# A change to a kernel

A Trainium2 kernel in raw Bass. Each change is traced through the code before it is run; then its result is given, and at the end why.

## The inputs

From the reference program:

~~~python
D_MODEL = 1024
BATCH = 1
SEQ = 1024
DEPTH = 1
N_META = 16
D_MIX = D_MODEL
EPS = 1e-6
N_ATTN_HEADS = 8
ATTN_HEAD_DIM = 64
D_ATTN = N_ATTN_HEADS * ATTN_HEAD_DIM
Q_RANK = 256
KV_RANK = 128
N_IDX_HEADS = 4
IDX_DIM = 64
TOPK_MAX = 256
Q_BLOCK = 128
N_REL_BUCKETS = 32
REL_MAX_DIST = 128
N_GDN_HEADS = 4
GDN_HEAD_DIM = 128
D_GDN = N_GDN_HEADS * GDN_HEAD_DIM
CONV_WIDTH = 4
CHUNK = 64
IN_PROJ_SPLITS = (Q_RANK, KV_RANK, IDX_DIM, N_IDX_HEADS, D_ATTN, D_GDN, D_GDN, D_GDN, D_GDN, N_GDN_HEADS, N_GDN_HEADS)
D_IN_PROJ = Q_RANK + KV_RANK + IDX_DIM + N_IDX_HEADS + D_ATTN + 4 * D_GDN + 2 * N_GDN_HEADS
kernel_name = "hybrid_dsa_gdn_parallel_heads"
_drawn_inputs = setup_inputs
def setup_inputs(seed: int = 0) -> dict:
    key = jax.random.key(seed)
    ks = jax.random.split(key, 20)
    nrm = jax.random.normal
    x = nrm(ks[0], (BATCH, SEQ, D_MODEL), jnp.float32)
    meta_tokens = nrm(ks[1], (N_META, D_MODEL), jnp.float32)
    rel_bias_table = 0.5 * nrm(ks[2], (N_REL_BUCKETS, N_ATTN_HEADS), jnp.float32)
    norm_gain = 1.0 + 0.02 * nrm(ks[3], (DEPTH, D_MODEL), jnp.float32)
    w_in = nrm(ks[4], (DEPTH, D_MODEL, D_IN_PROJ), jnp.float32) * D_MODEL ** -0.5
    cq_norm_gain = 1.0 + 0.02 * nrm(ks[5], (DEPTH, Q_RANK), jnp.float32)
    ckv_norm_gain = 1.0 + 0.02 * nrm(ks[6], (DEPTH, KV_RANK), jnp.float32)
    w_uq = nrm(ks[7], (DEPTH, Q_RANK, D_ATTN), jnp.float32) * Q_RANK ** -0.5
    w_ukv = nrm(ks[8], (DEPTH, KV_RANK, 2 * D_ATTN), jnp.float32) * KV_RANK ** -0.5
    w_q_idx = nrm(ks[9], (DEPTH, Q_RANK, N_IDX_HEADS * IDX_DIM), jnp.float32) * Q_RANK ** -0.5
    q_norm_gain = 1.0 + 0.02 * nrm(ks[10], (DEPTH, ATTN_HEAD_DIM), jnp.float32)
    k_norm_gain = 1.0 + 0.02 * nrm(ks[11], (DEPTH, ATTN_HEAD_DIM), jnp.float32)
    conv_w = nrm(ks[12], (DEPTH, CONV_WIDTH, 3 * D_GDN), jnp.float32) * CONV_WIDTH ** -0.5
    a_log = jnp.log(jax.random.uniform(ks[13], (DEPTH, N_GDN_HEADS), jnp.float32, minval=1.0, maxval=16.0))
    dt = jnp.exp(jax.random.uniform(ks[14], (DEPTH, N_GDN_HEADS), jnp.float32,
                                    minval=math.log(1e-3), maxval=math.log(1e-1)))
    dt_bias = dt + jnp.log(-jnp.expm1(-dt))
    gdn_norm_gain = 1.0 + 0.02 * nrm(ks[15], (DEPTH, GDN_HEAD_DIM), jnp.float32)
    w_out = nrm(ks[16], (DEPTH, D_MIX, D_MODEL), jnp.float32) * D_MIX ** -0.5
    return {"x": x, "meta_tokens": meta_tokens, "rel_bias_table": rel_bias_table, "norm_gain": norm_gain,
            "w_in": w_in, "cq_norm_gain": cq_norm_gain, "ckv_norm_gain": ckv_norm_gain, "w_uq": w_uq,
            "w_ukv": w_ukv, "w_q_idx": w_q_idx, "q_norm_gain": q_norm_gain, "k_norm_gain": k_norm_gain,
            "conv_w": conv_w, "a_log": a_log, "dt_bias": dt_bias, "gdn_norm_gain": gdn_norm_gain,
            "w_out": w_out}
def setup_inputs(seed=0):
    import zlib
    import numpy as np
    out = dict(_drawn_inputs(seed))
    spreads = {}
    factors = {'rel_bias_table': 3.254,
     'norm_gain': 4.288,
     'cq_norm_gain': 8.0,
     'ckv_norm_gain': 8.0,
     'q_norm_gain': 8.0,
     'k_norm_gain': 8.0,
     'gdn_norm_gain': 7.46}
    for name, (base, spread) in spreads.items():
        noise = np.random.default_rng([zlib.crc32(name.encode()), seed]).standard_normal(out[name].shape)
        drawn = base * np.exp(spread * noise) if base else spread * noise
        out[name] = __import__('jax').numpy.asarray(drawn.astype(out[name].dtype))
    for name, factor in factors.items():
        out[name] = (out[name] * factor).astype(out[name].dtype)
    return out
~~~

## The kernel

This version passes the check below. Parts that the changes do not touch are left out, as marked.

~~~python
import math
from contextlib import ExitStack
import concourse.bass as bass
import numpy as np
from concourse import mybir
F32 = mybir.dt.float32
BF16 = mybir.dt.bfloat16
I32 = mybir.dt.int32
ALU = mybir.AluOpType
ACT = mybir.ActivationFunctionType
AX = mybir.AxisListType
D, SEQ, META, EPS = 1024, 1024, 16, 1e-6
T = META + SEQ
HA, DA = 8, 64
HG, DG = 4, 128
# ... lines 16 to 19 left out
NT = NB + 1
ROWS = [META] + [128] * NB
OFF = [0] + [META + 128 * i for i in range(NB)]
KEYS = [META + 128 * (i + 1) for i in range(NB)]
SC0 = [sum(KEYS[:i]) for i in range(NB + 1)]
KD = D // 128
NA = 460
CHUNKS = [(0, 272), (272, 656), (656, 1040)]
FILL = -1.0e30
LOWEST = -3.0e38
MASKED = -1.5e38
TOPBITS = 32
N_REL = 32
SKEW = 383
def rel_onehot():
    dist = np.arange(SKEW, dtype=np.int32)[::-1] - 127
    n = np.maximum(dist, 0)
    nf = np.maximum(n, 1).astype(np.float32)
    large = 16 + (np.log(nf / 16) / math.log(128 / 16) * 16).astype(np.int32)
    bucket = np.where(n < 16, n, np.minimum(large, 31))
    out = np.zeros((N_REL, SKEW), np.float32)
    out[bucket, np.arange(SKEW)] += 1.0
# ... lines 42 to 72 stand in the diff
    if stage[0] == "x":
        return [stage]
    return {"rb": [f"{g}{h}" for g in ("ga", "gq") for h in range(4)] + (["eq"] if t else []), "w": ["w"],
            "os": ["so0", "so1", "so2", "so3", "ln", "ro"] if t else []}.get(stage, [])
def pool_steps(t, stage):
    ls = levels(t)
    if stage == "kk":
        return [f"m{l}" for l in ls[:2]]
    if stage[0] == "x":
        k = ls.index(int(stage[1:])) + 2
        return [f"m{ls[k]}"] if k < len(ls) else []
    return {"rb": ["qd"], "w": ["zg"]}.get(stage, []) if t else []
class Steps:
    def __init__(self, order, steps):
        self.value = {}
        for t, stage in order:
            for name in steps(t, stage):
                assert (t, name) not in self.value
                self.value[t, name] = len(self.value) + 1
    def __call__(self, t, name):
        return self.value[t, name]
def hybrid(nc, x, meta, rel, norm_gain, w_in, g_cq, g_ckv, w_uq, w_ukv, w_qi, g_qn, g_kn, conv_w, a_log,
           dt_bias, g_gdn, w_out, onehot, out):
    ctx = ExitStack()
    with ctx:
# ... lines 98 to 110 left out
        class Area:
            def __init__(self, ap):
                self.ap, self.at = ap, 0
            def take(self, *shape):
                n = int(np.prod(shape))
                v = self.ap[:, self.at:self.at + n]
                self.at += n
                assert self.at <= self.ap.shape[1], (self.at, self.ap.shape)
# ... lines 119 to 124 left out
        wslot = areaW[:, :].rearrange("p (s k n) -> p s k n", s=2, k=KD)
# ... lines 126 to 153 left out
        def blocks(n):
            return [free.pop(0).rearrange("p (h t) -> p h t", h=HG) for _ in range(n)]
        a = Area(areaQ[:, 0:5632])
        del free[0:11]
        zG, ygdn, yT, yA, xres = a.take(2, 512), a.take(2, 512), a.take(4, 128), a.take(2, 4, 128), a.take(2, D)
        kdec, bv, TTf, wT, qd, aq = (blocks(4) for _ in range(6))
        kbe, AT, ATm0, ATm1, Tf, Xf = (blocks(2) for _ in range(6))
        ATm = [ATm0, ATm1]
        compact = [free.pop(0) for _ in range(2)]
        TTc, Tc, Xc = ([b[:, 128 * j:128 * j + 128].rearrange("p (h t) -> p h t", h=HG) for b in compact]
                       for j in range(3))
        vnew, S = blocks(2)
# ... lines 166 to 172 left out
        t1, t2 = a.take(NT, 8), a.take(NT, 8)
# ... lines 174 to 179 left out
        ident, triu, ones = s.take(128), s.take(128), s.take(128)
        maskS, maskI = s.take(128), s.take(128)
        ic, negc1 = s.take(32), s.take(32)
# ... lines 183 to 187 left out
        alog, dtb = s.take(HG), s.take(HG)
# ... lines 189 to 204 left out
        ps = ctx.enter_context(nc.psum_tensor("ps", [128, 8, 512], F32))
# ... lines 206 to 234 left out
        g_pe, g_dve, g_act, g_pool = sem("gdn_pe"), sem("gdn_dve"), sem("gdn_act"), sem("gdn_pool")
        s_zg, s_yc, s_xr, s_out = ([sem(f"{n}{i}") for i in range(2)] for n in ("zg_in", "oa_in", "xres_in", "y_out"))
        ORDER = stage_order()
        PE, DV, AC, PO = (Steps(ORDER, f) for f in (pe_steps, dve_steps, act_steps, pool_steps))
        N_CONST, N_DCONST, N_PAR = 22, 3, 16 * 12
        def tok(t):
            return slice(OFF[t], OFF[t] + ROWS[t])
        def per_head(ap, n, width=128, heads=HG):
            return ap.unsqueeze(2).broadcast_to([n, heads, width])
        def all_heads(ap, n, width=128, heads=HG):
            return ap.unsqueeze(1).broadcast_to([n, heads, width])
# ... lines 246 to 255 left out
        GRP = [(p, tiles) for p in range(NP) for tiles in tiles_of(p // HP)]
        G0 = [sum(len(tiles_of(q // HP)) for q in range(p)) for p in range(NP + 1)]
        SQP = 13
        def ring_steps():
            by_step, nxt = [], 0
            for st in range(NP + LAG):
# ... lines 262 to 266 left out
                if st >= LAG:
                    p = st - LAG
                    for k in range(G0[p], G0[p + 1]):
                        now.append(("turn", k, "DA"[nxt % 2]))
# ... lines 271 to 277 left out
        AT_RING = {e[:2]: c for c, e in enumerate(FLAT)}
        def ring_read(c):
            who = FLAT[c][2]
            return (s_rd if who == "D" else s_ra), sum(e[2] == who for e in FLAT[:c + 1])
        def ring_bank(c):
            return 5 + c % 3
        def copy_group(copy, k):
            p, tiles = GRP[k]
            src = ps[:, ring_bank(AT_RING["turn", k]), :].rearrange("p (k t) -> p k t", k=4)
            nf, m = sum(kt > 0 for _, kt in tiles), len(tiles)
# ... lines 288 to 310 left out
        def _(sp):
# ... lines 312 to 320 left out
            for k in range(KD):
                sp.dma_start(wslot[:, 0, k, 0:452], wv[:, k, 0:452]).then_inc(s_w[0], 16)
                sp.dma_start(wslot[:, 0, k, 452:460], wv[:, k, 3012:3020]).then_inc(s_w[0], 16)
# ... lines 324 to 328 left out
            def load_group(g):
# ... lines 330 to 335 left out
                sp.dma_start(wslot[:, g % 2, :, :], src).then_inc(s_w[g % 2], 16)
# ... lines 337 to 342 left out
            def store_z(g, u):
                n = (g - 1) * NB + u
                sp.wait_ge(s_ze, n + 1)
                if g == 1:
                    m, cc = u // 2, u % 2
                    sp.dma_start(za_d[4 * cc:4 * cc + 4, :, m, :].rearrange("b p t -> p b t"),
# ... lines 349 to 378 left out
            def store(t):
                u = t - 1
                sp.wait_ge(g_dve, DV(t, "out"))
# ... lines 382 to 395 left out
        def _(pool):
# ... lines 397 to 418 left out
            link(nc.gpsimd.memset(ident, 0.0))
            link(sel(out=ident, in_=ident, compare_op=ALU.not_equal, fill=1.0, base=0, pattern=[[-1, 128]],
# ... lines 421 to 423 left out
            link(sel(out=triu, in_=ones, compare_op=ALU.is_ge, fill=0.0, base=0, pattern=[[1, 128]],
                     channel_multiplier=-1))
            link(nc.gpsimd.memset(maskS, 0.0))
            link(sel(out=maskI, in_=maskS, compare_op=ALU.is_ge, fill=FILL, base=0, pattern=[[1, 128]],
                     channel_multiplier=-1))
            link(sel(out=maskS, in_=maskS, compare_op=ALU.is_gt, fill=FILL, base=0, pattern=[[1, 128]],
                     channel_multiplier=-1))
            for n, l in enumerate(LEVELS):
                m = masks[:, n, :].rearrange("p (b f) -> p b f", f=2 * l)
                link(sel(out=m, in_=ones.rearrange("p (b f) -> p b f", f=2 * l), compare_op=ALU.is_ge, fill=0.0,
                         base=0, pattern=[[-2 * l, 128 // (2 * l)], [0, 2 * l]], channel_multiplier=1))
                link(sel(out=m, in_=m, compare_op=ALU.is_ge, fill=0.0, base=l - 1,
                         pattern=[[2 * l, 128 // (2 * l)], [0, 2 * l]], channel_multiplier=-1))
            m = masks[:, 6, :].rearrange("p (b f) -> p b f", f=32)
            link(sel(out=m, in_=ones.rearrange("p (b f) -> p b f", f=32), compare_op=ALU.is_ge, fill=0.0, base=0,
# ... lines 439 to 450 left out
            for m in range(CONV_POOL):
                pool.wait_ge(s_tap, m + 1)
                for k in range(2 * (CONV - 1)):
# ... lines 454 to 457 left out
                    nc.gpsimd.tensor_tensor(sums, sums, prod, ALU.add).then_inc(s_cvP, 1)
# ... lines 459 to 466 left out
            for p in range(NP):
# ... lines 468 to 471 left out
                for par in range(2):
                    nc.gpsimd.tensor_tensor(mbn[:, 2 * (p % 2) + par, 0:near],
                                            scores[:, SC0[i + 1] - near:SC0[i + 1]],
                                            bias[:, 2 * g + par, 256 - near:256], ALU.add).then_inc(s_mbn, 1)
# ... lines 476 to 490 left out
            for t, stage in ORDER:
# ... lines 492 to 496 left out
                if stage == "kk":
                    pool.wait_ge(g_dve, DV(t, "at"))
                    if t >= 2:
                        pool.wait_ge(g_pe, PE(t - 2, f"x{levels(t - 2)[-1]}"))
                    mask(t, 0)
                    mask(t, 1)
                if stage[0] == "x":
                    k = levels(t).index(int(stage[1:]))
                    if k + 2 < len(levels(t)):
                        pool.wait_ge(g_pe, PE(t, stage))
                        mask(t, k + 2)
                if stage == "w" and t:
# ... lines 509 to 511 left out
                    nc.gpsimd.tensor_tensor(z4, z4, all_heads(ggd, 128), ALU.mult).then_inc(g_pool, 1)
        @block.scalar
        def _(act):
# ... lines 515 to 642 left out
            for step in range(NP + LAG):
# ... lines 644 to 662 left out
                if step == SQP + NT + 3:
                    act.wait_ge(s_gd, G_CB)
                    glink(A(skbe, rv1, ACT.Exp))
                    glink(A(skd, t2[:, :, 0:4], ACT.Exp))
                    glink(A(beta, lnb, ACT.Exp))
                    glink(A(cd, tot, ACT.Exp))
            def heads(b):
                return ps[:, b, :].rearrange("p (h t) -> p h t", h=HG)
            for t, stage in ORDER:
                n, s_, r_ = ROWS[t], t % 2, t % 4
                if stage == "rb":
                    for name, buf in (("ga", AT[s_]), ("gq", aq[r_])):
                        act.wait_ge(g_dve, DV(t, name))
                        for h in range(HG):
                            A(buf[0:n, h, 0:n], buf[0:n, h, 0:n], ACT.Exp, bias=cb[0:n, t, h:h + 1]).then_inc(g_act, 1)
                    if t:
                        if t >= 5:
                            act.wait_ge(g_pe, PE(t - 4, "o"))
                        A(qd[r_], heads(2 * s_ + 1), ACT.Exp).then_inc(g_act, 1)
                if stage[0] == "x":
                    act.wait_ge(g_pe, PE(t, stage))
                    if int(stage[1:]) <= 16:
                        nc.scalar.copy(Xc[s_], ps[:, 2 * s_, 0:128].rearrange("p (h t) -> p h t", h=HG)).then_inc(g_act, 1)
                    else:
                        nc.scalar.copy(Xf[s_], heads(2 * s_)).then_inc(g_act, 1)
                if stage == "w":
                    act.wait_ge(g_pe, PE(t, "w"))
                    if t >= 5:
                        act.wait_ge(g_pe, PE(t - 4, "v"))
                    nc.scalar.copy(wT[r_][:, :, 0:n], heads(2 * s_)[:, :, 0:n]).then_inc(g_act, 1)
                if stage == "os" and t:
                    act.wait_ge(g_pe, PE(t, "o"))
                    if t > 1:
                        act.wait_ge(g_dve, DV(t - 1, "y"))
                    for h in range(HG):
# ... lines 698 to 704 left out
        def _(dve):
# ... lines 706 to 718 left out
            def h_turned(t):
                n = ROWS[t]
                for b in range(2):
                    dve.wait_ge(s_xT, 2 * t + b + 1)
                    bank = ps[:, 2 * (t % 2) + b, :].rearrange("p (k t) -> p k t", k=4)[:, :, 0:n]
                    V.tensor_tensor(hT[:, 4 * b:4 * b + 4, tok(t)], bank, per_head(gain[:, 4 * b:4 * b + 4], 128, n, 4),
# ... lines 725 to 759 left out
            glink(V.tensor_tensor(t2[:, :, 4:8], ba[:, :, 4:8], all_heads(dtb, 128, 4, NT), ALU.add))
            glink(V.tensor_scalar(t2[:, :, 0:4], ba[:, :, 0:4], -1.0, None, ALU.mult))
            glink(V.tensor_scalar(t1, t2, -1.0, None, ALU.mult))
            glink(V.tensor_tensor(t1, t1, t2, ALU.max))
            glink(V.tensor_scalar(t2, t2, 0.0, None, ALU.max))
            assert g[0] == G_ABS
            dve.wait_ge(s_ga, 3)
            glink(V.tensor_tensor(t1, t1, t2, ALU.add))
            glink(V.tensor_scalar(lnb, t1[:, :, 0:4], -1.0, None, ALU.mult))
            glink(V.scalar_tensor_tensor(gg, t1[:, :, 4:8], -1.0, all_heads(alog, 128, 4, NT), ALU.mult, ALU.mult))
            assert g[0] == G_GG
            dve.wait_ge(s_const, N_CONST)
            glink(V.memset(ic, 0.0))
            for b in range(4):
                rows = slice(32 * b, 32 * b + 32)
                glink(V.tensor_copy(ic[rows], ident[rows, 32 * b:32 * b + 32]))
            for n, l in enumerate(LEVELS):
                m = masks[:, n, :].rearrange("p (b c f) -> p b c f", c=2, f=l)
                glink(V.memset(m[:, :, 0, :], 0.0))
            glink(V.memset(negc1, 0.0))
            V.tensor_scalar(negc1.rearrange("p (b c) -> p b c", c=2)[:, :, 1],
                            ic.rearrange("p (b c) -> p b c", c=2)[:, :, 0], -1.0, None, ALU.mult)
            dve.wait_ge(s_gp, 1)
            p1 = ps[:, 5, 0:8 * NT].rearrange("p (c t h) -> p c t h", c=2, h=4)
            V.tensor_copy(dec, p1[:, 0])
            glink(V.tensor_copy(tot, p1[:, 1]))
            assert g[0] == G_DEC, g
            for n in range(HI * (NB - 1)):
# ... lines 788 to 793 left out
                else:
                    dve.wait_ge(s_acc, n)
                    V.scalar_tensor_tensor(sc, R[:, n % 2, 0:KEYS[i]], widx[:, i + 1, h:h + 1], sc, ALU.mult,
                                           ALU.add).then_inc(s_acc, 1)
# ... lines 798 to 807 left out
            def count(i, at, op, init):
                n = KEYS[i]
                tlink(V.tensor_scalar(junk[:, 0:n], scores[:, SC0[i]:SC0[i] + n], at, init, op, ALU.add,
# ... lines 811 to 814 left out
            tlink(V.tensor_scalar(sgn, cnt[:, 0:NI], float(TOPK), 1.0, ALU.is_ge, ALU.subtract))
            tlink(V.tensor_tensor(ofs, sgn, negc, ALU.mult))
            tlink(V.tensor_scalar(sgn, sgn, 2.0, 1.0, ALU.mult, ALU.add))
# ... lines 818 to 832 left out
            tlink(V.tensor_scalar(need[:, 0:NI], cnt[:, 0:NI], -1.0, float(TOPK), ALU.mult, ALU.add))
            V.memset(scores[:, 0:KEYS[0]], 0.0).then_inc(s_pen, 1)
            for i in range(1, NB):
                sc, at, nk = scores[:, SC0[i]:SC0[i] + KEYS[i]], thr[:, i - 1:i], KEYS[i]
                tlink(V.tensor_scalar(eq[:, 0:nk], sc, at, None, ALU.is_equal))
                tlink(V.tensor_tensor_scan(cum[:, 0:nk], eq[:, 0:nk], junk[:, 0:nk], 0.0, ALU.add, ALU.bypass))
                tlink(V.scalar_tensor_tensor(drop[:, 0:nk], cum[:, 0:nk], need[:, i - 1:i], eq[:, 0:nk], ALU.is_gt,
                                             ALU.mult))
                tlink(V.scalar_tensor_tensor(sc, sc, at, drop[:, 0:nk], ALU.is_ge, ALU.subtract))
                V.tensor_scalar(sc, sc, -1.0, FILL, ALU.add, ALU.mult).then_inc(s_pen, 1)
            def conv_tap(m, j):
# ... lines 844 to 846 left out
                V.scalar_tensor_tensor(staging[:, :], conv[:, m, j:j + T], cw[:, j, m:m + 1], staging[:, :],
                                       ALU.mult, ALU.add).then_inc(s_cvD, 1)
# ... lines 849 to 853 left out
            def logit_ops(p):
                i, g = p // HP, p % HP
                near, lo0, base = (144 if i == 0 else 256), split(i), logit_base(p)
                far = KEYS[i] - near
                out = []
                for par in range(2):
                    n, buf = HA * i + 2 * g + par, 2 * (p % 3) + par
                    if far:
                        out.append(("far", n, buf, far, lo0, 1024 * par + base))
                for par in range(2):
                    n, buf = HA * i + 2 * g + par, 2 * (p % 3) + par
                    out.append(("near", n, buf, far, lo0, 1024 * par + base))
                return out
            def logits(what, n, buf, far, lo0, at):
                i, p = n // HA, n // 2
                if what == "far":
                    first = -LOWEST
                    if lo0:
                        V.tensor_tensor_reduce(L[:, buf, 0:lo0], Lm[:, n % HA, :], scores[:, SC0[i]:SC0[i] + lo0],
                                               1.0, first, ALU.add, ALU.min, mx[:, n, 1:2]).then_inc(s_meta, 1)
                        dve.wait_ge(s_meta, n % HA + 1)
                        first = mx[:, n, 1:2]
                    V.tensor_tensor_reduce(L[:, buf, lo0:far], pf[:, at:at + far - lo0],
                                           scores[:, SC0[i] + lo0:SC0[i] + far],
                                           1.0, first, ALU.add, ALU.min, mx[:, n, 0:1]).then_inc(s_far, 1)
# ... lines 879 to 884 left out
                V.tensor_tensor_reduce(L[:, buf, far:KEYS[i]], pf[:, at + far - lo0:at + KEYS[i] - lo0],
                                       mbn[:, 2 * (p % 2) + n % 2, 0:near],
                                       1.0, first, ALU.add, ALU.min, mx[:, n, 1:2]).then_inc(s_red, 1)
            def read_ring(what, k):
                c = AT_RING[what, k]
                bank = ps[:, ring_bank(c), :]
                dve.wait_ge(s_ring, c + 1)
                if what == "turn":
# ... lines 893 to 895 left out
                elif what == "ssq":
                    n = ROWS[k]
                    V.tensor_copy(ssq[0:n, k, :], bank[0:n, 0:8]).then_inc(s_rd, 1)
                elif what == "meta":
                    V.tensor_copy(Lm.rearrange("p (g r) t -> p g r t", r=2)[:, :, k, :],
                                  bank[:, 0:HP * META].rearrange("p (g t) -> p g t", g=HP)).then_inc(s_rd, 1)
                else:
                    dve.wait_ge(s_za[k % 2], 16 * (k // 2 + 1))
                    V.tensor_tensor(zA[:, k % 2, :], bank, zA[:, k % 2, :], ALU.mult).then_inc(s_rd, 1)
# ... lines 905 to 913 left out
            for step in range(NP + LAG):
                ops = logit_ops(step) if step < NP else []
                if ops:
                    dve.wait_ge(s_S, step + 1)
                    if step >= 3:
                        dve.wait_ge(s_ring, AT_RING["turn", G0[step - 2] - 1] + 1)
# ... lines 920 to 929 left out
                for what, k, who in RING[step]:
                    if who == "D" and what != "meta":
                        read_ring(what, k)
                    if what == "turn" and k in GATE_AT:
# ... lines 934 to 940 left out
                if step == SQP + NT + 2:
                    dve.wait_ge(s_ga, 4)
                    glink(V.scalar_tensor_tensor(rv1, ssq[:, :, 4:8], -0.5, dec, ALU.mult, ALU.add))
                    glink(V.tensor_tensor(rv1, rv1, lnb, ALU.add))
                    V.scalar_tensor_tensor(rv2, ssq[:, :, 0:4], -0.5, dec, ALU.mult, ALU.add)
                    glink(V.scalar_tensor_tensor(cb, ssq[:, :, 4:8], -0.5, dec, ALU.mult, ALU.subtract))
                    glink(V.tensor_scalar(rv2, rv2, -0.5 * math.log(DG), None, ALU.add))
                    glink(V.tensor_tensor(t2[:, :, 0:4], cb, tot, ALU.add))
# ... lines 949 to 953 left out
            glink(V.memset(AT[0], 0.0))
            assert g[0] == G_ALL, g
            def bank(b):
                return ps[:, b, :].rearrange("p (h t) -> p h t", h=HG)
            def flat(ap):
                return ap.rearrange("p h t -> p (h t)")
            bd32 = masks[:, 6, :].rearrange("p (b t) -> p b t", b=4).unsqueeze(1).broadcast_to([128, HG, 4, 32])
            def spread(dst, src):
                return V.tensor_tensor(dst.rearrange("p h (b t) -> p h b t", b=4),
                                       src.unsqueeze(2).broadcast_to([128, HG, 4, 32]), bd32, ALU.mult)
            def norm_keys(t):
                n, s_, r_ = ROWS[t], t % 2, t % 4
                dve.wait_ge(g_pe, PE(t, "kn"))
                if t >= 4:
                    dve.wait_ge(g_pe, PE(t - 4, "s"))
                V.tensor_tensor(kbe[s_][0:n], bank(2 * s_)[0:n], per_head(skbe[0:n, t], n), ALU.mult).then_inc(g_dve, 1)
                V.tensor_tensor(kdec[r_][0:n], bank(2 * s_)[0:n], per_head(skd[0:n, t], n), ALU.mult).then_inc(g_dve, 1)
                dve.wait_ge(g_pe, PE(t, "vn"))
                V.tensor_tensor(bv[r_][0:n], bank(2 * s_ + 1)[0:n], per_head(beta[0:n, t], n), ALU.mult).then_inc(g_dve, 1)
            def exponents(t):
                n, s_, r_ = ROWS[t], t % 2, t % 4
                dve.wait_ge(g_pe, PE(t, "rb"))
                if t >= 2:
                    dve.wait_ge(g_pool, PO(t - 2, f"m{levels(t - 2)[-1]}"))
                V.tensor_tensor(AT[s_][0:n, :, 0:n], bank(2 * s_)[0:n, :, 0:n], all_heads(maskS[0:n, 0:n], n, n),
                                ALU.add).then_inc(g_dve, 1)
                V.tensor_tensor(aq[r_][0:n, :, 0:n], bank(2 * s_ + 1)[0:n, :, 0:n], all_heads(maskI[0:n, 0:n], n, n),
                                ALU.add).then_inc(g_dve, 1)
            def products(t):
                n, s_, r_ = ROWS[t], t % 2, t % 4
                kk = pf[0:n, 1024 * s_:1024 * s_ + 1024].rearrange("p (h g t) -> p h g t", h=HG, g=2)
                at, q = AT[s_], aq[r_]
                dve.wait_ge(g_pe, PE(t, "kk"))
# ... lines 987 to 999 stand in the diff
            def merge(t, l):
                s_, r_ = t % 2, t % 4
                dve.wait_ge(g_pe, PE(t, f"y{l}"))
                if l <= 16:
                    V.tensor_tensor(Tc[s_], Tc[s_], ps[:, 2 * s_ + 1, 0:128].rearrange("p (h t) -> p h t", h=HG),
                                    ALU.subtract).then_inc(g_dve, 1)
                    dve.wait_ge(g_dve, DV(t, f"tc{l}"))
                    if l == 16:
                        spread(Tf[s_], Tc[s_]).then_inc(g_dve, 1)
                    V.transpose(flat(TTc[s_]), flat(Tc[s_])).then_inc(g_dve, 1)
                    dve.wait_ge(g_dve, DV(t, f"ttc{l}"))
# ... lines 1011 to 1019 stand in the diff
                    V.tensor_copy(S, bank(4)).then_inc(g_dve, 1)
                    return
                for h in range(HG):
                    V.scalar_tensor_tensor(S[:, h, :], S[:, h, :], cd[:, t, h:h + 1], bank(4)[:, h, :], ALU.mult,
                                           ALU.add).then_inc(g_dve, 1)
            def gate_tile(t):
                u = t - 1
                dve.wait_ge(g_act, AC(t, "ro"))
                dve.wait_ge(g_pool, PO(t, "zg"))
                if u >= 2:
                    dve.wait_ge(g_pe, PE(t - 2, "yt"))
                for h in range(HG):
                    V.scalar_tensor_tensor(ygdn[:, u % 2, 128 * h:128 * h + 128], bank(5)[:, h, :],
                                           ro[:, h:h + 1], zG[:, u % 2, 128 * h:128 * h + 128], ALU.mult,
                                           ALU.mult).then_inc(g_dve, 1)
            for t, stage in ORDER:
                u = t - 1
                if stage == "nat":
                    norm_keys(t)
                elif stage == "rb":
# ... lines 1040 to 1045 stand in the diff
                elif stage == "os":
                    state(t)
                elif stage == "yt":
                    gate_tile(t)
                elif stage[0] == "y":
# ... lines 1051 to 1057 stand in the diff
                    V.tensor_tensor(xres[:, u % 2, :], pf[:, 3072:4096], xres[:, u % 2, :], ALU.add).then_inc(g_dve, 1)
        @block.tensor
        def _(pe):
            mm, turn = nc.tensor.matmul, nc.tensor.transpose
            pe.wait_ge(s_const, 3)
            def turn_x(t):
                n = ROWS[t]
                pe.wait_ge(s_xn, t + 1)
                for b in range(2):
                    if t >= 2:
                        pe.wait_ge(s_hn, 2 * (t - 2) + b + 1)
                    for k in range(4):
                        ins = turn(ps[:, 2 * (t % 2) + b, 128 * k:128 * k + n],
                                   xin[0:n, t % 2, 128 * (4 * b + k):128 * (4 * b + k + 1)], ident[0:n, 0:n])
                    ins.then_inc(s_xT, 1)
            def proj_a(t):
                n, b = ROWS[t], 4 + t % 2
                pe.wait_ge(s_hn, 2 * (t + 1))
                if t == 0:
                    pe.wait_ge(s_w[0], 16 * 2 * KD)
# ... lines 1078 to 1080 left out
                for k in range(KD):
                    ins = mm(ps[0:n, b, 0:NA], hT[:, k, tok(t)], wslot[:, 0, k, 0:NA], start=k == 0, stop=k == KD - 1)
                ins.then_inc(s_pA, 1)
            def turn_c(t):
# ... lines 1085 to 1090 left out
                for k in range(4):
                    ins = turn(ps[:, 6 + t % 2, 128 * k:128 * k + n], cn[0:n, t % 2, 128 * k:128 * k + 128],
                               ident[0:n, 0:n])
# ... lines 1094 to 1105 left out
            for n in range(4):
                m, cc = n // 2, n % 2
                if n >= 2:
                    pe.wait_ge(s_qie, n - 1)
                for k in range(2):
                    ins = mm(ps[:, 6 + n % 2, :], wqi[:, k, 128 * m:128 * m + 128],
                             cT[:, k, META + 512 * cc:META + 512 * cc + 512], start=k == 0, stop=k == 1)
                ins.then_inc(s_qi, 1)
            pe.wait_ge(s_gd, G_GG)
            for cidx, m in ((0, triu), (1, ones)):
                o = ps[:, 5, 36 * cidx:36 * cidx + 36].rearrange("p (t h) -> p t h", h=4)
                mm(o[:, 0, :], m[0:META, :], gg[0:META, 0, :], start=True, stop=True)
                ins = mm(o[:, 1:, :], m, gg[:, 1:, :], start=True, stop=True)
# ... lines 1119 to 1121 left out
            for n in range(HI * (NB - 1)):
# ... lines 1123 to 1125 left out
                r = slice(64 * (h % 2), 64 * (h % 2) + 64)
                for lo, hi in pieces(KEYS[i]):
                    ins = mm(pf[:, 1536 * (n % 2) + lo:1536 * (n % 2) + hi], qiT[r, h // 2, 128 * i:128 * i + 128],
# ... lines 1129 to 1132 left out
            for h in range(HA):
                if h >= 2:
                    pe.wait_ge(s_rbe, h - 1)
                mm(ps[:, 6 + h % 2, 0:SKEW], relt[:, h:h + 1].broadcast_to([N_REL, 128]), oneh[0:N_REL],
# ... lines 1137 to 1139 left out
            def up(t):
# ... lines 1141 to 1144 left out
                mm(ps[0:n, 0, :], cT[:, 2, tok(t)], wukv[:, 0:512], start=True, stop=True)
                for k in range(2):
                    mm(ps[0:n, 1, :], cT[:, k, tok(t)], wuq[:, k, :], start=k == 0, stop=k == 1)
                mm(ps[0:n, 4, :], cT[:, 2, tok(t)], wukv[:, 512:1024], start=True, stop=True).then_inc(s_kq, 1)
            def turn_kq(t):
# ... lines 1150 to 1155 left out
                for j in range(8 if t else 4):
                    ins = turn(ps[:, 6 + j // 4, 128 * (j % 4):128 * (j % 4) + n],
                               qkn[0:n, t % 2, 128 * j:128 * j + 128], ident[0:n, 0:n])
                ins.then_inc(s_kqT, 1)
            def gate(n):
# ... lines 1161 to 1165 left out
                for k in range(KD):
                    m, cc = u // 2, u % 2
                    w, hh = ((wslot[:, 1, k, 128 * m:128 * m + 128], hT[:, k, META + 512 * cc:META + 512 * cc + 512])
                             if g == 1 else (hT[:, k, tok(u + 1)], wslot[:, 0, k, :]))
                    ins = mm(ps[:, 2 + n % 2, :], w, hh, start=k == 0, stop=k == KD - 1)
# ... lines 1171 to 1182 left out
            for n in range(36):
# ... lines 1184 to 1188 left out
                for k in range(KD):
                    ins = mm(ps[:, n % 4, 0:hi - lo], wslot[:, g % 2, k, 128 * m:128 * m + 128], hT[:, k, lo:hi],
# ... lines 1191 to 1198 left out
            def dots(p):
                i, g = p // HP, p % HP
                lo0, base = split(i), logit_base(p)
                if KEYS[i] > 512 and p:
                    pe.wait_ge(s_red, 2 * p)
                elif p >= 2:
                    pe.wait_ge(s_red, 2 * (p - 1))
                for lo, hi in pieces(KEYS[i] - lo0):
                    for par in range(2):
                        r = slice(64 * par, 64 * par + 64)
                        ins = mm(pf[:, 1024 * par + base + lo:1024 * par + base + hi],
                                 qT[r, g, 128 * i:128 * i + 128], kT[r, g, lo0 + lo:lo0 + hi], start=True, stop=True)
                ins.then_inc(s_S, 1)
            def dots_meta(par):
                b, i = fill("meta", par), NB - 1
                r = slice(64 * par, 64 * par + 64)
                for g in range(HP):
                    ins = mm(ps[:, b, META * g:META * g + META], qT[r, g, 128 * i:128 * i + 128], kT[r, g, 0:META],
                             start=True, stop=True)
                ins.then_inc(s_ring, 1)
            def turn_group(k):
                p, tiles = GRP[k]
                pe.wait_ge(s_P, 2 * (p + 1))
                b = fill("turn", k)
                for j, (par, kt) in enumerate(tiles):
                    ins = turn(ps[0:ROWS[kt], b, 128 * j:128 * j + 128], L[:, 2 * (p % 3) + par, tok(kt)], ident)
                ins.then_inc(s_ring, 1)
            def weigh(k):
                p, tiles = GRP[k]
# ... lines 1228 to 1230 left out
                pe.wait_ge(*ring_read(AT_RING["turn", k]))
                for j, (par, kt) in enumerate(tiles):
                    h = 2 * g + par
                    ins = mm(ps[DA * par:DA * par + DA, 4, 128 * g:128 * g + 128],
# ... lines 1235 to 1237 left out
            def sum_squares(t):
                pe.wait_ge(s_sqk, t + 1)
                b = fill("ssq", t)
                for j in range(8):
                    ins = mm(ps[0:ROWS[t], b, j:j + 1], sqk[:, 128 * j:128 * j + ROWS[t]], ones[:, 0:1],
                             start=True, stop=True)
                ins.then_inc(s_ring, 1)
            def scale_rows(i):
                pe.wait_ge(s_ri, i + 1)
                b = fill("scale", i)
                for g in range(HP):
                    for par in range(2):
                        h = 2 * g + par
                        ins = mm(ps[DA * par:DA * par + DA, b, 128 * g:128 * g + 128],
                                 rinv[:, i % 2, h:h + 1].broadcast_to([128, DA]), ident, start=True, stop=True)
                ins.then_inc(s_ring, 1)
            for step in range(NP + LAG):
# ... lines 1255 to 1259 left out
                for what, k, _ in RING[step]:
                    if what == "ssq":
                        sum_squares(k)
                    elif what == "turn":
# ... lines 1264 to 1266 left out
                    elif what == "scale":
                        scale_rows(k)
            for k in range(len(GRP) - 2, len(GRP)):
                weigh(k)
            pe.wait_ge(s_on, NB)
            pe.wait_ge(s_gd, G_ALL)
            def col(b, h, w=128):
                return ps[:, b, 128 * h:128 * h + w]
            for t, stage in ORDER:
                n, s_, r_, u = ROWS[t], t % 2, t % 4, t - 1
                cols = slice(3 + OFF[t], 3 + OFF[t] + n)
                b0, b1 = 2 * s_, 2 * s_ + 1
                if stage == "nat":
                    if t >= 2:
                        pe.wait_ge(g_act, AC(t - 2, "w"))
                    for b, g in ((b0, 1), (b1, 2)):
                        for h in range(HG):
                            ins = turn(ps[0:n, b, 128 * h:128 * h + 128], conv4[:, g, h, cols], ident)
                        ins.then_inc(g_pe, 1)
                elif stage == "rb":
# ... lines 1287 to 1294 stand in the diff
                    if t:
                        pe.wait_ge(g_act, AC(t, "eq"))
                    for h in range(HG):
                        o = pf[0:n, 512 * b0 + 256 * h:512 * b0 + 256 * h + 256]
# ... lines 1299 to 1309 stand in the diff
                                rows = slice(32 * b, 32 * b + 32)
                                ins = mm(ps[rows, b0, 32 * h:32 * h + 32], ATm[k % 2][s_][:, h, rows], Tc[s_][:, h, :],
                                         start=True, stop=True)
                        else:
                            ins = mm(col(b0, h), ATm[k % 2][s_][:, h, :], Tf[s_][:, h, :], start=True, stop=True)
                    ins.then_inc(g_pe, 1)
                elif stage[0] == "y" and stage != "yt":
                    l = int(stage[1:])
                    pe.wait_ge(g_act, AC(t, f"x{l}"))
                    pe.wait_ge(g_dve, DV(t, f"ttf{l // 2}"))
                    for h in range(HG):
                        if l <= 16:
                            for b in range(4):
                                rows = slice(32 * b, 32 * b + 32)
# ... lines 1324 to 1333 stand in the diff
                    for h in range(HG):
                        ins = mm(col(b0, h, n), kbe[s_][0:n, h, :], TTf[r_][0:n, h, 0:n], start=True, stop=True)
                    ins.then_inc(g_pe, 1)
                elif stage == "v":
                    pe.wait_ge(g_act, AC(t, "w"))
                    if t:
                        pe.wait_ge(g_dve, DV(t - 1, "s"))
                    for h in range(HG):
                        o = ps[0:n, 4, 128 * h:128 * h + 128]
                        ins = mm(o, TTf[r_][0:n, h, 0:n], bv[r_][0:n, h, :], start=True, stop=t == 0)
                        if t:
                            ins = mm(o, wT[r_][:, h, :], S[:, h, :], start=False, stop=True)
                    ins.then_inc(g_pe, 1)
                elif stage == "os":
                    pe.wait_ge(g_dve, DV(t, "vnew"))
# ... lines 1349 to 1355 stand in the diff
                        ins.then_inc(g_pe, 1)
                    for h in range(HG):
                        ins = mm(col(4, h), kdec[r_][0:n, h, :], vnew[0:n, h, :], start=True, stop=True)
# ... lines 1359 to 1384 stand in the diff
def kernel(**inputs):
    import concourse.bacc as bacc
    from concourse.bass_utils import run_bass_kernel_spmd
    inputs = dict(inputs, onehot=rel_onehot())
    nc = bacc.Bacc("TRN2", target_bir_lowering=False, num_devices=1)
    arrays, args = {}, []
    for name in _INS:
        arr = np.ascontiguousarray(inputs[name])
        arrays[f"in_{name}"] = arr
        args.append(nc.dram_tensor(f"in_{name}", arr.shape, mybir.dt.from_np(arr.dtype), kind="ExternalInput").ap())
    y = nc.dram_tensor("y", (1, SEQ, D), F32, kind="ExternalOutput").ap()
    hybrid(nc, *args, y)
    r = run_bass_kernel_spmd(nc, [arrays], core_ids=[0])
    return r.results[0]["y"]
~~~

## The check

Each version is built for the chip and then run in the instruction-level simulator with its race detector on. The run must end, and the outputs must be finite and agree with the reference within bounds. A version can fail by a data race, a semaphore race, a deadlock, NaN or inf, wrong values, a read of memory that it has not written, or a refusal by the build. The simulator fills memory that was never written with NaN and refuses most reads of bytes that still belong to an earlier tile.

## Change 1, to the kernel above

~~~diff
--- before.py
+++ after.py
@@ -42,31 +42,43 @@
     out[N_REL - 1, :] -= 1.0
     return out
 LEVELS = [2, 4, 8, 16, 32, 64]
-PRE = ["nat", "rb", "kk"] + [f"{c}{l}" for l in LEVELS for c in "xy"] + ["w"]
+PRE = ["nat", "rb", "kk", "cc"] + [f"{c}{l}" for l in LEVELS for c in "xy"] + ["w"]
 def levels(t):
     return LEVELS[:3] if t == 0 else LEVELS
-REC = [["0v"], ["0os"], ["0o0"], ["0yt", "1v"], ["0c"], ["1os", "0o1"], ["0o2"], ["0o3", "0fin"], ["1o0"], ["1yt"], ["1c"],
-       ["1o1"], ["1o2"], ["1o3", "1fin"]]
-def rec_stages(tiles):
-    return [[(tiles[int(r[0])], r[1:]) for r in line
-             if int(r[0]) < len(tiles) and (tiles[int(r[0])] or r[1:] in ("v", "os"))] for line in REC]
+REC_AT = [["v"], ["os"], ["p0"], ["p1"], ["p2", "yt"], ["p3", "c"], ["p4"], ["p5"], ["p6", "p7", "fin"]]
+HALF = len(REC_AT)
+def pre_list(t):
+    return [stage for stage in PRE if stage[0] not in "xy" or int(stage[1:]) in levels(t)]
+def first_slot(t):
+    return 0 if t == 0 else len(pre_list(0)) + HALF * (t - 2)
 def stage_order():
-    order, last = [], []
-    for tiles in [(0, 1), (2, 3), (4, 5), (6, 7), (8,)]:
-        for n, stage in enumerate(PRE):
-            order += [(t, stage) for t in tiles if stage[0] not in "xy" or int(stage[1:]) in levels(t)]
-            order += last[n] if n < len(last) else []
-        last = rec_stages(tiles)
-    return order + sum(last, [])
+    order = []
+    for slot in range(first_slot(NT + 2)):
+        def pre(t):
+            k = slot - first_slot(t)
+            return [(t, pre_list(t)[k])] if 0 <= k < len(pre_list(t)) else []
+        for t in range(NT):
+            if first_slot(t) <= slot - HALF or t == 0:
+                order += pre(t)
+        for t in range(NT):
+            k = slot - first_slot(t + 2)
+            if 0 <= k < HALF:
+                order += [(t, stage) for stage in REC_AT[k] if t or stage in ("v", "os")]
+        for t in range(1, NT):
+            if first_slot(t) > slot - HALF:
+                order += pre(t)
+    return order
 def pe_steps(t, stage):
-    return {"nat": ["kn", "vn"], "os": ["o", "s"] if t else ["s"], "o0": [], "o1": [], "o2": [], "o3": ["out"],
-            "fin": [], "c": []}.get(stage, [stage])
+    return {"nat": ["kn", "vn"], "os": ["o", "s"] if t else ["s"], "p7": ["out"],
+            "fin": [], "c": []}.get(stage, [] if stage[0] == "p" else [stage])
 def dve_steps(t, stage):
     if stage[0] == "y" and stage != "yt":
         l = int(stage[1:])
-        return ([f"tc{l}"] + ["tf16"] * (l == 16) + [f"ttc{l}"] if l <= 16 else ["tf32"] * (l == 32)) + [f"ttf{l}"]
+        if l <= 16:
+            return [f"tc{l}"] + ["tf16"] * (l == 16) + [f"ttc{l}", f"ttf{l}"]
+        return ["tfa", "tfb", "ttfa", "ttf32"] if l == 32 else ["ttf64"]
     return {"nat": ["kbe", "kdec", "bv"], "rb": ["ga", "gq"],
-            "kk": ["at", "aq", "t0", "t1", "t2", "t3", "tc1", "ttc1", "ttf1"], "v": ["vnew"],
+            "kk": ["at", "aq"], "cc": ["t1", "tc1", "ttc1", "ttf1"], "v": ["vnew"],
             "os": ["s0", "s1", "s2", "s"] if t else ["s"], "yt": ["y0", "y1", "y2", "y"], "c": ["yt"],
             "fin": ["out"]}.get(stage, [])
 def act_steps(t, stage):
@@ -987,13 +999,13 @@
                 dve.wait_ge(g_act, AC(t, "gq3"))
                 V.tensor_tensor(at[0:n, :, 0:n], kk[:, :, 1, 0:n], at[0:n, :, 0:n], ALU.mult).then_inc(g_dve, 1)
                 V.tensor_tensor(q[0:n, :, 0:n], kk[:, :, 0, 0:n], q[0:n, :, 0:n], ALU.mult).then_inc(g_dve, 1)
-                dve.wait_ge(g_dve, DV(t, "at"))
-                for b in range(4):
-                    rows = slice(32 * b, 32 * b + 32)
-                    V.tensor_tensor(TTc[s_][rows], at[rows, :, 32 * b:32 * b + 32], all_heads(negc1[rows], 32, 32),
-                                    ALU.mult).then_inc(g_dve, 1)
-                dve.wait_ge(g_dve, DV(t, "t3"))
-                V.tensor_tensor(TTc[s_], TTc[s_], all_heads(ic, 128, 32), ALU.add).then_inc(g_dve, 1)
+            def base(t):
+                s_, r_ = t % 2, t % 4
+                blocks_ = ps[:, 2 * s_, 0:128].rearrange("p (h t) -> p h t", h=HG)
+                dve.wait_ge(g_pe, PE(t, "cc"))
+                V.tensor_tensor(blocks_, blocks_, all_heads(negc1, 128, 32), ALU.mult).then_inc(g_dve, 1)
+                dve.wait_ge(g_dve, DV(t, "t1"))
+                V.tensor_tensor(TTc[s_], blocks_, all_heads(ic, 128, 32), ALU.add).then_inc(g_dve, 1)
                 dve.wait_ge(g_dve, DV(t, "tc1"))
                 V.transpose(flat(Tc[s_]), flat(TTc[s_])).then_inc(g_dve, 1)
                 spread(TTf[r_], TTc[s_]).then_inc(g_dve, 1)
@@ -1011,9 +1023,20 @@
                     spread(TTf[r_], TTc[s_]).then_inc(g_dve, 1)
                 else:
                     if l == 32:
-                        V.tensor_tensor(Tf[s_], Tf[s_], bank(2 * s_ + 1), ALU.subtract).then_inc(g_dve, 1)
-                    b = 2 * s_ if l == 32 else 2 * s_ + 1
-                    V.tensor_tensor(TTf[r_], TTf[r_], bank(b), ALU.subtract).then_inc(g_dve, 1)
+                        for q in (1, 3):
+                            new, old = slice(32 * q, 32 * q + 32), slice(32 * q - 32, 32 * q)
+                            V.tensor_tensor(Tf[s_][new, :, old], Tf[s_][new, :, old],
+                                            ps[new, 2 * s_, 0:128].rearrange("p (h t) -> p h t", h=HG),
+                                            ALU.subtract).then_inc(g_dve, 1)
+                        for q in (1, 3):
+                            new, old = slice(32 * q, 32 * q + 32), slice(32 * q - 32, 32 * q)
+                            V.tensor_tensor(TTf[r_][old, :, new], TTf[r_][old, :, new],
+                                            ps[old, 2 * s_ + 1, 0:128].rearrange("p (h t) -> p h t", h=HG),
+                                            ALU.subtract).then_inc(g_dve, 1)
+                    else:
+                        V.tensor_tensor(TTf[r_][0:64, :, 64:128], TTf[r_][0:64, :, 64:128],
+                                        ps[0:64, 2 * s_ + 1, 0:256].rearrange("p (h t) -> p h t", h=HG),
+                                        ALU.subtract).then_inc(g_dve, 1)
             def state(t):
                 dve.wait_ge(g_pe, PE(t, "s"))
                 if t == 0:
@@ -1040,6 +1063,8 @@
                     exponents(t)
                 elif stage == "kk":
                     products(t)
+                elif stage == "cc":
+                    base(t)
                 elif stage == "v":
                     dve.wait_ge(g_pe, PE(t, "v"))
                     V.tensor_copy(vnew[0:ROWS[t]], bank(4)[0:ROWS[t]]).then_inc(g_dve, 1)
@@ -1051,7 +1076,7 @@
                     merge(t, int(stage[1:]))
                 elif stage == "c":
                     dve.wait_ge(g_pe, PE(t, "yt"))
-                    V.tensor_copy(yT, bank(7)).then_inc(g_dve, 1)
+                    V.tensor_copy(yT, bank(5)).then_inc(g_dve, 1)
                 elif stage == "fin":
                     dve.wait_ge(g_pe, PE(t, "out"))
                     dve.wait_ge(s_xr[u % 2], 16 * (u // 2 + 1))
@@ -1287,8 +1312,7 @@
                     for b, rv, name in ((b0, rv1, "kdec"), (b1, rv2, "bv")):
                         pe.wait_ge(g_dve, DV(t, name))
                         for h in range(HG):
-                            ins = mm(col(b, h, n), rv[0:n, t, h:h + 1].broadcast_to([n, 128]), ident[0:n, 0:n],
-                                     start=True, stop=True)
+                            ins = turn(col(b, h, n), rv[0:n, t, h:h + 1].broadcast_to([n, 128]), ident[0:n, 0:n])
                     ins.then_inc(g_pe, 1)
                 elif stage == "kk":
                     pe.wait_ge(g_dve, DV(t, "gq"))
@@ -1299,11 +1323,18 @@
                         ins = mm(o.rearrange("p (g t) -> p g t", g=2)[:, :, 0:n], conv4[:, 1, h, cols],
                                  conv4[:, 0:2, h, cols], start=True, stop=True)
                     ins.then_inc(g_pe, 1)
+                elif stage == "cc":
+                    pe.wait_ge(g_dve, DV(t, "aq"))
+                    for b in range(4):
+                        rows = slice(32 * b, 32 * b + 32)
+                        ins = mm(ps[rows, b0, 0:128].rearrange("p (h t) -> p h t", h=HG), ident[:, rows],
+                                 AT[s_][:, :, rows], start=True, stop=True)
+                    ins.then_inc(g_pe, 1)
                 elif stage[0] == "x":
                     l = int(stage[1:])
                     k = levels(t).index(l)
                     pe.wait_ge(g_pool, PO(t, f"m{l}"))
-                    pe.wait_ge(g_dve, DV(t, {2: "ttc1", 32: "tf16", 64: "ttf32"}.get(l, f"tc{l // 2}")))
+                    pe.wait_ge(g_dve, DV(t, {2: "ttc1", 32: "tf16", 64: "tfb"}.get(l, f"tc{l // 2}")))
                     for h in range(HG):
                         if l <= 16:
                             for b in range(4):
@@ -1324,10 +1355,16 @@
                                 ins = mm(ps[rows, b1, 32 * h:32 * h + 32], TTf[r_][:, h, rows], Xc[s_][:, h, :],
                                          start=True, stop=True)
                         else:
-                            if l == 32:
-                                mm(col(b1, h), TTf[r_][:, h, :], Xf[s_][:, h, :], start=True, stop=True)
-                            ins = mm(col(b0 if l == 32 else b1, h), Xf[s_][:, h, :], TTf[r_][:, h, :],
-                                     start=True, stop=True)
+                            if l == 64:
+                                ins = mm(ps[0:64, b1, 64 * h:64 * h + 64], Xf[s_][:, h, 0:64], TTf[r_][:, h, 64:128],
+                                         start=True, stop=True)
+                                continue
+                            for q in (1, 3):
+                                new, old = slice(32 * q, 32 * q + 32), slice(32 * q - 32, 32 * q)
+                                mm(ps[new, b0, 32 * h:32 * h + 32], TTf[r_][:, h, new], Xf[s_][:, h, old],
+                                   start=True, stop=True)
+                                ins = mm(ps[old, b1, 32 * h:32 * h + 32], Xf[s_][:, h, old], TTc[s_][:, h, :],
+                                         start=True, stop=True)
                     ins.then_inc(g_pe, 1)
                 elif stage == "w":
                     pe.wait_ge(g_dve, DV(t, f"ttf{levels(t)[-1]}"))
@@ -1349,7 +1386,7 @@
                     if t:
                         pe.wait_ge(g_pool, PO(t, "qd"))
                         if t > 1:
-                            pe.wait_ge(g_dve, DV(t - 1, "y"))
+                            pe.wait_ge(g_dve, DV(t - 1, "yt"))
                         for h in range(HG):
                             mm(col(5, h), qd[r_][:, h, :], S[:, h, :], start=True, stop=False)
                             ins = mm(col(5, h), aq[r_][:, h, :], vnew[:, h, :], start=False, stop=True)
@@ -1359,26 +1396,25 @@
                     ins.then_inc(g_pe, 1)
                 elif stage == "yt":
                     pe.wait_ge(g_dve, DV(t, "y"))
-                    if t > 1:
-                        pe.wait_ge(g_dve, DV(t - 1, "out"))
                     for j in range(4):
-                        ins = turn(ps[:, 7, 128 * j:128 * j + 128], ygdn[:, u % 2, 128 * j:128 * j + 128], ident)
+                        ins = turn(ps[:, 5, 128 * j:128 * j + 128], ygdn[:, u % 2, 128 * j:128 * j + 128], ident)
                     ins.then_inc(g_pe, 1)
-                elif stage[0] == "o":
-                    if stage == "o0":
+                elif stage[0] == "p":
+                    if stage == "p0":
                         if t == 1:
                             pe.wait_ge(s_w[0], 16 * (2 * KD + 3))
                             pe.wait_ge(s_w[1], 16 * 4)
                         pe.wait_ge(s_yc[u % 2], 16 * (u // 2 + 1))
                         if t > 1:
                             pe.wait_ge(g_dve, DV(t - 1, "out"))
-                    if stage == "o1":
+                    if stage == "p4":
                         pe.wait_ge(g_dve, DV(t, "yt"))
                     q = int(stage[1])
-                    for k in range(4 * (q % 2), 4 * (q % 2) + 4):
+                    part, half_ = q // 4, q // 2 % 2
+                    for k in range(4 * part + 2 * (q % 2), 4 * part + 2 * (q % 2) + 2):
                         y = yA[:, u % 2, k, :] if k < 4 else yT[:, k - 4, :]
-                        ins = mm(ps[:, 6 + q // 2, :], y, wslot[:, q // 2, k, :], start=k == 0, stop=k == 7)
-                    if q == 3:
+                        ins = mm(ps[:, 6 + half_, :], y, wslot[:, half_, k, :], start=k == 0, stop=k == 7)
+                    if q == 7:
                         ins.then_inc(g_pe, 1)
 _INS = ["x", "meta_tokens", "rel_bias_table", "norm_gain", "w_in", "cq_norm_gain", "ckv_norm_gain", "w_uq", "w_ukv",
         "w_q_idx", "q_norm_gain", "k_norm_gain", "conv_w", "a_log", "dt_bias", "gdn_norm_gain", "w_out", "onehot"]
~~~

### Trace

1. Hunks in order.
 - Top: `PRE` gains "cc"; `stage_order` is staggered by `HALF`; `o0..o3` become `p0..p7`; step lists are renamed.
 - `products`/`base`: the base block goes through PE into bank 2s_, then in-place DVE work on it, then `TTc`.
 - `merge`: l=32 and l=64 update sub-blocks of `Tf`/`TTf` from banks 2s_ and 2s_+1.
 - DVE dispatch: "cc" is added, and `yT` is copied from bank 5.
 - PE "rb": `mm` becomes `turn`. PE "cc" is new. x64 waits `tfb`. The y32/y64 matmuls become narrow.
 - PE "os" waits `yt` of t-1. "yt" writes bank 5 and loses its wait on `out`. The output projection is split in eight.

2. Order by hand. `pre_list(0)` has 4+6+1 = 11 stages, the others 17; `HALF` is 9. `first_slot` gives 0, 2, 11, 20, ..., so for t≥1 it is 9t-7. The pre stages of t≥1 fill slots 9t-7 to 9t+9. `REC_AT` of t fills 9t+11 to 9t+19. For t=8 that is 83 to 91, and the range ends at `first_slot(11)` = 92. The older and younger loops have complementary conditions, so nothing is dropped or doubled. Same-parity pre stages do not overlap: t ends at 9t+9 and t+2 begins at 9t+11 (t=0 ends at 10, t=2 begins at 11).

3. Do the counts match the names? kk: two increments, `at`, `aq`. cc: the multiply is `t1`, the add `tc1`, the transpose `ttc1`, the spread `ttf1`; four and four. l=32: two `Tf` writes are `tfa`, `tfb`, and two `TTf` writes are `ttfa`, `ttf32`. l=64: one, `ttf64`. PE: "cc" once after its loop, `out` at `if q == 7`, p0..p6 none. "c" and "cc" are told apart by equality tests, and "yt" is excluded from the y branch. The counts close.

4. cc matmul. `ident[:, rows]` (128×32) against `AT[s_][:, :, rows]` (128×4×32) gives AT[rows, h, rows] in `ps[rows, b0, 0:128]`, the block the old per-quadrant product read. Could unwritten AT rows enter? For t=0 only 16×16 is written, but `glink(V.memset(AT[0], 0.0))` precedes `pe.wait_ge(s_gd, G_ALL)`. For t=1, n=128 covers AT[1]. Masked entries are exp of about -1e30, which is 0, so the contraction stays finite.

5. Bank b0 around cc. The kk products fill b0 and b1; DVE reads both in `products`, and cc waits `aq`, the second read. `base` waits PE "cc", writes in place, waits `t1`, and reads again. Each instruction has one PSUM input and one SBUF input, and the write is fp32, which the Trainium skill's PSUM page allows. x2 next writes b0 and waits `ttc1`, after `tc1`. Closed, self-read included.

6. Is AT overwritten under cc? `exponents(t+2)` waits PE rb of t+2, issued after cc(t). The Trainium skill's TensorE page says matmuls complete in program order. The pool reader is covered by `PO(t - 2, ...)`.

7. y32 mathematics. X = ATmᵀ·Tf, with the level mask leaving only odd 32-blocks of rows against their even partners. Output `ps[new, b0]` is T[new,:]·X[:,old], the old b1 result restricted to its non-zero block. The other product uses `TTc[s_][:, h, :]` with rows of all four blocks stacked. Does that mix blocks? X[:, old] is non-zero only in rows `new`, so the sum keeps `TTc[new]`, equal to TTf[new, new] before the update. For q=1: old 0:32, new 32:64; for q=3: old 64:96, new 96:128. The merge reads the swapped banks the same way: b0 for `Tf`, b1 for `TTf`.

8. y32 ordering. b0 held X, and `AC(t, "x32")` waits for its copy. b1 was last read by the l=16 subtraction, before `ttf16`, which y32 awaits; `TTc` is final at `ttc16`, also earlier. Afterwards x64 writes b0 after `tfb`, when both b0 reads are done; the DVE may then still read b1, another bank. y64 writes b1 after `ttf32`. The last `ins` carries the one increment. `base(t+2)` rewrites `TTc` only after PE cc(t+2), behind y32(t).

9. y64. `Xf[:, h, 0:64]` against `TTf[:, h, 64:128]` gives 64×64 per head at column 64h, 256 columns in all; the merge reads `0:256` on partitions 0:64. X is non-zero only in rows 64:128 and columns 0:64, and `TTf` is zero in rows 64:128 of columns 0:64, so the dropped parts are zeros. `continue` leaves `ins` set for the increment. Output starts 0, 32, 64 and 96 are column-tile positions.

10. rb transposes. `turn(col(b,h,n), rv[...].broadcast_to([n,128]), ident[0:n,0:n])` takes [n,128] to [128,n], the shape of `turn_x`. By the skill's formula in.T @ identity, the result equals the replaced product. Data is fp32, so the pairing hazard the PSUM page gives for 1- and 2-byte transposes does not apply. The zero-step operand was already a stationary operand; whether the builder's transpose adds a restriction, the Trainium skill does not say.

11. Bank 5 now carries both o and the transposed output. PE "yt" waits `y`, the last gate read; the gate waited `ro`, and the scalar square work precedes `ro` in `act_steps`. "c" waits PE "yt". os(t) for t>1 waits `DV(t - 1, "yt")`, the copy out. t=1 has no earlier o. Closed.

12. The removed wait on `out` protected bank 7 from the transposes; bank 7 now gets only projections, and p0 waits `DV(t - 1, "out")`. `yT` is single: c(t) waits PE yt(t), behind p7(t-1). q=0..7 maps to half 0 k 0-3, half 1 k 0-3, half 0 k 4-7, half 1 k 4-7. One start and one stop fall per bank, and nothing else writes banks 6 and 7. p4 awaits `yt`.

13. Rings under the new overlap. nat(t+2) at slot 9t+11 waits `AC(t,"w")` from slot 9t+9. `TTf`, `bv`, `wT` rotate by four; v(t-4) lies well ahead. `kbe` is read by w(t-2) before PE nat(t). `S` and `vnew` are single: v(t) waits `s` of t-1, state(t) waits PE "s", and the `vnew` copy waits PE v(t), behind os(t-1).

14. Deadlock? PE, ACT, DVE and Pool follow `ORDER`, and the printed waits name earlier entries or an acyclic chain within a stage (os: PE o, ACT; PE s, DVE; yt: DVE, then PE). The sync loads of zG, yA and xres are left out. w(t) on Pool falls at slot 9t+9, and out(t-2) at 9t+1, so reuse by two is satisfied. Even a load held behind fin(t-1), slot 9t+10, would not stop p7(t-1): from w(t) to p7(t-1) PE waits on no step of Pool.

15. Forecast: no failing line was found. The riskiest new access is PE "yt" into bank 5, closed by its wait on `y` and by os waiting `DV(t - 1, "yt")`. Residual doubt lies in the omitted sync and scalar lines and in the broadcast operand of the transpose. A pass is expected.

Verdict before the run: it passes the check (chance of passing: 83 in 100).

### Result

The version passed the check. It also gave the right result on a Trainium2 chip.

## Why change 1 passed

A near version failed with a data race:

~~~text
PsumBankConflict: PSUM bank conflict (core 0): PE WRITE(ps) and the earlier DVE READ(ps) both use PSUM bank 2, partitions 0-31, and nothing orders them: the earlier instruction is DVE instruction #882 and engine PE is only synchronized with DVE instructions through #881.
Prior Instruction I-4040 : DVE TensorTensor out=[dt.float32@areaQ_set+10272:[[12864, 32], [128, 4], [1, 32]]] in=[dt.float32@areaQ_set+10272:[[12864, 32], [128, 4], [1, 32]], dt.float32@ps_set+1024:[[4096, 32], [1, 128]]] op=AluOpType.subtract  update:S[gdn_dve]++1
[cut]
~~~

From that version to this one:

~~~diff
--- before.py
+++ after.py
@@ -1027,10 +1027,10 @@
                             new, old = slice(32 * q, 32 * q + 32), slice(32 * q - 32, 32 * q)
                             V.tensor_tensor(Tf[s_][new, :, old], Tf[s_][new, :, old],
-                                            ps[new, 2 * s_ + 1, 0:128].rearrange("p (h t) -> p h t", h=HG),
+                                            ps[new, 2 * s_, 0:128].rearrange("p (h t) -> p h t", h=HG),
                                             ALU.subtract).then_inc(g_dve, 1)
                         for q in (1, 3):
                             new, old = slice(32 * q, 32 * q + 32), slice(32 * q - 32, 32 * q)
                             V.tensor_tensor(TTf[r_][old, :, new], TTf[r_][old, :, new],
-                                            ps[old, 2 * s_, 0:128].rearrange("p (h t) -> p h t", h=HG),
+                                            ps[old, 2 * s_ + 1, 0:128].rearrange("p (h t) -> p h t", h=HG),
                                             ALU.subtract).then_inc(g_dve, 1)
                     else:
@@ -1362,7 +1362,7 @@
                             for q in (1, 3):
                                 new, old = slice(32 * q, 32 * q + 32), slice(32 * q - 32, 32 * q)
-                                mm(ps[new, b1, 32 * h:32 * h + 32], TTf[r_][:, h, new], Xf[s_][:, h, old],
+                                mm(ps[new, b0, 32 * h:32 * h + 32], TTf[r_][:, h, new], Xf[s_][:, h, old],
                                    start=True, stop=True)
-                                ins = mm(ps[old, b0, 32 * h:32 * h + 32], Xf[s_][:, h, old], TTc[s_][:, h, :],
+                                ins = mm(ps[old, b1, 32 * h:32 * h + 32], Xf[s_][:, h, old], TTc[s_][:, h, :],
                                          start=True, stop=True)
                     ins.then_inc(g_pe, 1)
~~~

The place most easily broken is bank `b0` between the l=32 merge and stage x64. Change 1 lets x64 start earlier: its wait goes from `ttf32` to `tfb`. That is sound only if both DVE reads of `b0` are done at `tfb`. They are: the new `merge` takes the `Tf` blocks from `ps[new, 2 * s_, 0:128]`, counted as `tfa` and `tfb`, and the `TTf` blocks from `2 * s_ + 1`. The later `b1` reads, `ttfa` and `ttf32`, are covered because y64 writes `b1` after waiting `ttf32`.

The near version had the banks the other way round. Its `ttfa` read `b0`, bank 2 for odd t, at partitions 0-31 (`old` for q=1), after `tfb`. The message names that read: a subtract from `ps_set+1024`, instruction #882, with PE synchronized only through #881, which fits `tfb`. The PE writer is not identified; likely it is x64's matmul into `col(b0, h)`. Before change 1 the `TTf` subtraction also read `b0`, but x64 waited `ttf32`.

The rule comes from the message and the PSUM page of the Trainium skill: two engines on one bank and 32-partition quadrant need an order between them. The chip result was right.

The trace in hindsight. The forecast was right. Step 8 decided it: "x64 writes b0 after `tfb`, when both b0 reads are done; the DVE may then still read b1, another bank", which is the arrangement the near version lacked. Step 15 ranked bank 5 as the riskiest access, while the near failure lies in step 8's bank. Step 10 left the transpose's broadcast operand open and step 14 the omitted loads; the pass settles both for this build and run. Step 11 rested partly on left-out scalar lines for the square work before `ro`.

To carry over. When a wait is moved to an earlier count of a multi-part PSUM evacuation, list which bank each part reads and check that every read of the bank about to be rewritten is at or before that count.
